# A change to a kernel

A Trainium2 kernel in raw Bass. Each change is traced through the code before it is run; then its result is given, and at the end why.

## The inputs

From the reference program:

~~~python
D_MODEL = 2048
BATCH = 1
SEQ = 256
DEPTH = 2
DEC_BATCH = 8
DEC_SEQ = 4
PAST_LEN = 2048
PAGE_SIZE = 128
N_MIXERS = 2
N_A_LAYERS = (DEPTH + 1) // 2
N_B_LAYERS = DEPTH // 2
A_HEADS = 8
A_DK = D_MODEL // (2 * A_HEADS)
A_DV = D_MODEL // A_HEADS
A_CHUNK = 64
B_EXPAND = 2
B_DINNER = B_EXPAND * D_MODEL
B_HEADDIM = 64
B_HEADS = B_DINNER // B_HEADDIM
B_GROUPS = 8
B_DSTATE = 128
B_DCONV = 4
B_CONV_DIM = B_DINNER + 2 * B_GROUPS * B_DSTATE
B_CHUNK = 128
D_FF = 5632
FFN_CONV = 3
EPS = 1e-6
kernel_name = 'hybrid_mlstm_mamba2_convffn_step'
F32 = jnp.float32
_drawn_inputs = setup_inputs
def setup_inputs(seed: int = 0) -> dict:
    key = jax.random.key(seed)
    ks = iter(jax.random.split(key, 48))
    def nrm(shape, scale):
        return scale * jax.random.normal(next(ks), shape, F32)
    a_cols = 2 * A_HEADS * A_DK + 2 * A_HEADS * A_DV + 2 * A_HEADS
    b_cols = B_DINNER + B_CONV_DIM + B_HEADS
    i_bias = nrm((N_A_LAYERS, A_HEADS), 0.1)
    f_bias = jnp.linspace(3.0, 6.0, A_HEADS, dtype=F32)[None] + nrm((N_A_LAYERS, A_HEADS), 0.1)
    dt0 = jnp.exp(jax.random.uniform(next(ks), (N_B_LAYERS, B_HEADS), F32, math.log(1e-3), math.log(1e-1)))
    b_dt_bias = dt0 + jnp.log(-jnp.expm1(-dt0))
    b_A_log = jnp.log(jax.random.uniform(next(ks), (N_B_LAYERS, B_HEADS), F32, 1.0, 16.0))
    return {
        'x_prompt': nrm((BATCH, SEQ, D_MODEL), 1.0),
        'x_sample': nrm((DEC_BATCH, DEC_SEQ, D_MODEL), 1.0),
        'state_mlstm_C': nrm((N_A_LAYERS, DEC_BATCH, A_HEADS, A_DK, A_DV), 0.3),
        'state_mlstm_n': nrm((N_A_LAYERS, DEC_BATCH, A_HEADS, A_DK), 0.3),
        'state_mlstm_m': nrm((N_A_LAYERS, DEC_BATCH, A_HEADS), 1.0),
        'state_ssm': nrm((N_B_LAYERS, DEC_BATCH, B_HEADS, B_HEADDIM, B_DSTATE), 0.5),
        'state_ssm_conv': nrm((N_B_LAYERS, DEC_BATCH, B_DCONV - 1, B_CONV_DIM), 1.0),
        'state_ffn_conv': nrm((DEPTH, DEC_BATCH, FFN_CONV - 1, 2 * D_FF), 1.0),
        'norm_mix': 1.0 + nrm((DEPTH, D_MODEL), 0.05),
        'norm_ffn': 1.0 + nrm((DEPTH, D_MODEL), 0.05),
        'norm_final': 1.0 + nrm((D_MODEL,), 0.05),
        'a_w_in': nrm((N_A_LAYERS, D_MODEL, a_cols), D_MODEL ** -0.5),
        'a_b_if': jnp.concatenate([i_bias, f_bias], axis=-1),
        'a_w_out': nrm((N_A_LAYERS, A_HEADS * A_DV, D_MODEL), (A_HEADS * A_DV) ** -0.5),
        'b_w_in': nrm((N_B_LAYERS, D_MODEL, b_cols), D_MODEL ** -0.5),
        'b_conv_w': nrm((N_B_LAYERS, B_DCONV, B_CONV_DIM), B_DCONV ** -0.5),
        'b_conv_b': nrm((N_B_LAYERS, B_CONV_DIM), 0.02),
        'b_dt_bias': b_dt_bias,
        'b_A_log': b_A_log,
        'b_D': 1.0 + nrm((N_B_LAYERS, B_HEADS), 0.1),
        'b_norm_w': 1.0 + nrm((N_B_LAYERS, B_DINNER), 0.05),
        'b_w_out': nrm((N_B_LAYERS, B_DINNER, D_MODEL), B_DINNER ** -0.5),
        'f_w_up': nrm((DEPTH, D_MODEL, 2 * D_FF), D_MODEL ** -0.5),
        'f_conv_w': nrm((DEPTH, FFN_CONV, 2 * D_FF), FFN_CONV ** -0.5),
        'f_conv_b': nrm((DEPTH, 2 * D_FF), 0.02),
        'f_w_down': nrm((DEPTH, D_FF, D_MODEL), D_FF ** -0.5),
    }
def setup_inputs(seed=0):
    import zlib
    import numpy as np
    out = dict(_drawn_inputs(seed))
    spreads = {}
    factors = {'f_conv_b': 3.875}
    for name, (base, spread) in spreads.items():
        noise = np.random.default_rng([zlib.crc32(name.encode()), seed]).standard_normal(out[name].shape)
        drawn = base * np.exp(spread * noise) if base else spread * noise
        out[name] = __import__('jax').numpy.asarray(drawn.astype(out[name].dtype))
    for name, factor in factors.items():
        out[name] = (out[name] * factor).astype(out[name].dtype)
    return out
~~~

## The kernel

This version passes the check below. Parts that the changes do not touch are left out, as marked.

~~~python
from contextlib import ExitStack
import numpy as np
import concourse.bass as bass
from concourse import mybir
F32 = mybir.dt.float32
F32R = mybir.dt.float32r
ACT = mybir.ActivationFunctionType
ALU = mybir.AluOpType
P = 128
D_MODEL = 2048
KT = D_MODEL // P
TP, NB, SL = 256, 8, 4
TS = NB * SL
T = TP + TS
A_HEADS, A_DK, A_DV = 8, 128, 256
# ... lines 16 to 18 left out
FT = D_FF // P
FH = FT // 2
# ... lines 21 to 26 stand in the diff
C_AOUT = C_AIN + 6 * A_HEADS
C_F0 = C_AOUT + KT
C_FHALF = 2 * FH + 2 * KT
C_BGATE = C_F0 + 2 * C_FHALF
C_BIN = C_BGATE + 1
C_PART = KT // 2
# ... lines 33 to 37 left out
N_FHALF = 2 * FH + KT
N_BIN = N_F0 + 2 * N_FHALF + 1
# ... lines 40 to 45 left out
ED_BIN = ED_F0 + 2 * KT
ED_F1 = ED_BIN + 4 * KT
def b_place(u, p):
    if not u.terms and u.base in (0, B_GROUPS - 1):
        return 0 if u.base == 0 else 12
    return 4 if p == 1 else 8
class Count:
    def __init__(self, base, *terms):
        self.base, self.terms = base, terms
    def plus(self, n):
        return Count(self.base + n, *self.terms)
    def times(self, n):
        return Count(self.base * n, *[(r, s * n) for r, s in self.terms])
    def add(self, reg, step):
        if isinstance(reg, int):
            return Count(self.base + reg * step, *self.terms)
        return Count(self.base, *self.terms, (reg, step))
    def half(self):
        return Count(self.base // 2, *[(r, s // 2) for r, s in self.terms])
    @property
    def value(self):
        v = self.base
        for r, s in self.terms:
            v = r * s + v
        return v
def wait(eng, sem, count):
    if isinstance(count, int):
        count = Count(count)
    if count.base <= 0:
        return
    eng.wait_ge(sem, count.value)
# ... lines 77 to 80 left out
        self.eng, self.sem, self.n = eng, sem, 0
# ... lines 82 to 89 left out
def trunk(nc, d, o):
    with ExitStack() as ctx:
        def sb(name, shape, dt=F32, stack=ctx):
            return stack.enter_context(nc.sbuf_tensor(name, shape, dt))
        def sem(name):
# ... lines 95 to 98 left out
        w_raw = sb("w_raw", [P, 2, CH])
        w_hi = sb("w_hi", [P, 2, CH], F32R)
        w_lo = sb("w_lo", [P, 2, CH], F32R)
# ... lines 102 to 145 left out
        with ExitStack() as st:
            act_hi = sb("act_hi", [P, FH, T], F32R, st)
            act_lo = sb("act_lo", [P, FH, T], F32R, st)
# ... lines 149 to 152 left out
            f_act = sb("f_act", [P, 2, T], F32, st)
# ... lines 154 to 189 left out
        b_cm = b_rows[:, 1, :].rearrange("p (b x) -> p b x", x=TS + SL)
        b_cm_of = [b_rows[:, 1, TS * b:TS * (b + 1)] for b in range(NB)]
        b_ys = b_rows[:, 2, 0:P]
        b_th = work[:, :, :].rearrange("p a t -> p (a t)")[:, 0:BP]
# ... lines 194 to 201 stand in the diff
        act_own, dve_own, pool_own, pool_passed, pe_passed = map(sem, (
            "act_own", "dve_own", "pool_own", "pool_passed", "pe_passed"))
        squared, sq_added, mean_ready, var_ready, root_ready = map(sem, (
            "squared", "sq_added", "mean_ready", "var_ready", "root_ready"))
        hn_hi_ready, hn_lo_ready, rstd_ready = map(sem, (
            "hn_hi_ready", "hn_lo_ready", "rstd_ready"))
        a_n_in, ga_exp, ga_onep, ga_ln, ga_logs, ga_rows, ga_turned, ga_done = map(sem, (
            "a_n_in", "ga_exp", "ga_onep", "ga_ln", "ga_logs", "ga_rows", "ga_turned", "ga_done"))
        a_sel_ready, a_scores, a_kv0, a_dlog, a_dexp, a_kv0_tok, a_probs, a_v1, a_v1_tok, a_vmask = map(sem, (
            "a_sel_ready", "a_scores", "a_kv0", "a_dlog", "a_dexp", "a_kv0_tok", "a_probs", "a_v1", "a_v1_tok",
            "a_vmask"))
        a_num, a_htmp, a_hhi, a_hlo, a_cupd, a_cadd, a_cp_ready = map(sem, (
            "a_num", "a_htmp", "a_hhi", "a_hlo", "a_cupd", "a_cadd", "a_cp_ready"))
        a_c_in, a_c_out = [sem("a_c_in0"), sem("a_c_in1")], [sem("a_c_out0"), sem("a_c_out1")]
        picks_ready = sem("picks_ready")
        a_cp_out, a_nm_out, a_steps, a_otanh, a_klow, a_yraw, a_ysr, ga_high, ga_low = map(sem, (
            "a_cp_out", "a_nm_out", "a_steps", "a_otanh", "a_klow", "a_yraw", "a_ysr", "ga_high", "ga_low"))
        f_old_in, f_prefix, f_tap0, f_tap1, f_conved, f_gated, f_silu, f_prod, f_ahi, f_alo, f_kept, f_new_out = map(sem, (
            "f_old_in", "f_prefix", "f_tap0", "f_tap1", "f_conved", "f_gated", "f_silu", "f_prod", "f_ahi", "f_alo",
            "f_kept", "f_new_out"))
        gb_exp, gb_onep, gb_ln, gb_logs, gb_rows, gb_turned, gb_done, gb_high, gb_low = map(sem, (
            "gb_exp", "gb_onep", "gb_ln", "gb_logs", "gb_rows", "gb_turned", "gb_done", "gb_high", "gb_low"))
        b_old_in, b_prefix, b_tap0, b_taps, b_conved, b_tanh, b_silu, b_kept, b_new_out, b_ztanh, b_zready = map(sem, (
            "b_old_in", "b_prefix", "b_tap0", "b_taps", "b_conved", "b_tanh", "b_silu", "b_kept", "b_new_out",
            "b_ztanh", "b_zready"))
        b_cbx, b_cbx_out, b_xt_out, b_xs, b_xs_out, b_bmask, b_selr, b_rowsr, b_dlog, b_dexp, b_wts, b_xwr = map(sem, (
            "b_cbx", "b_cbx_out", "b_xt_out", "b_xs", "b_xs_out", "b_bmask", "b_selr", "b_rowsr", "b_dlog", "b_dexp",
            "b_wts", "b_xwr"))
        gb_faded, gb_spread, b_cmr, b_yraw, b_ysr, b_gsum = map(sem, (
            "gb_faded", "gb_spread", "b_cmr", "b_yraw", "b_ysr", "b_gsum"))
        b_yst, b_decayed, b_sadd, b_spr, b_yg, b_gsq, b_gms, b_gvar, b_groot, b_gn, b_ghi, b_glo = map(sem, (
            "b_yst", "b_decayed", "b_sadd", "b_spr", "b_yg", "b_gsq", "b_gms", "b_gvar", "b_groot", "b_gn", "b_ghi",
            "b_glo"))
        b_s_in, b_sT_in, b_s_out, b_sp_out, b_steps, b_xhigh, b_xlow, b_blow = map(sem, (
            "b_s_in", "b_sT_in", "b_s_out", "b_sp_out", "b_steps", "b_xhigh", "b_xlow", "b_blow"))
        def packed(ap):
            return ap[:, TP:T].rearrange("p (b l) -> p b l", l=SL)
        def f_samples(ap):
            return ap[:, TP + 2:FP].rearrange("p (b l) -> p b l", l=SL + 2)
# ... lines 241 to 247 left out
        N_CONSTS = 16 * len(CONSTS)
        block = ctx.enter_context(nc.Block())
# ... lines 250 to 256 stand in the diff
            for n in range(4):
                sp.dma_start(x[:, 4 * n:4 * n + 4, :], d["x"][:, 4 * n:4 * n + 4, :]).then_inc(x_in[n], 16)
            load(Count(1), d["wa_in"][0], CH)
            for tile, name in CONSTS:
                sp.dma_start(tile[:], d[name]).then_inc(consts_in, 16)
            sp.dma_start(a_n[:], d["a_n"]).then_inc(a_n_in, 16)
# ... lines 263 to 296 left out
            b_in(Count(7), Count(C_BIN + 86))
            b_out(Count(2), Count(C_BIN + 96))
            b_out(Count(3), Count(C_BIN + 104))
            ffn(C_F1, d["wf_up1"], d["wf_down1"])
# ... lines 301 to 309 stand in the diff
                    end = last and k == len(tiles) - 1
# ... lines 311 to 316 stand in the diff
                return nc.tensor.matmul(out, lhs, rhs, start=start, stop=stop, skip_group_check=True)
            def project(c, taken, bank):
                wait(pe, proj_taken, taken)
                gemm(c, bank, hn_hi, hn_lo, range(KT))
            def norm(k):
                wait(pe, sq_added, KT * (k + 1))
                mm(ps[:, M0, 0:T], mean_mat[:], sumsq[:]).then_inc(mean_ready, 1)
# ... lines 324 to 336 left out
            def a_mix(u, p, j):
                q, k, v0, v1 = (a_io[:, p, n, :] for n in range(4))
                if j == 0:
                    wait(pe, a_sel_ready, u.plus(1))
                    wait(pe, proj_taken, u.times(6).plus(1 + 4))
# ... lines 342 to 410 left out
            def out_chunk(c, n0, m, added, hi, lo, tiles, ready=None, ready_at=None):
                for e in range(2):
                    wait(pe, res_added, added.plus(e - 3))
                    gemm(c, (n0 + 2 * m + e) % 4, hi, lo, tiles, at=8 * e, done=e == 1,
                         each=(lambda k: wait(pe, ready, ready_at[k])) if ready is not None and e == 0 else None)
# ... lines 416 to 425 left out
            out_part(Count(C_AOUT + C_PART), N_AOUT, Count(KT), a_out_hi, a_out_lo, range(8, KT), a_hlo, range(9, KT + 1))
            def ffn(layer, c0, n0, ea0, ed0, k):
                def up_four(h, i, first=False):
                    for j in range(4):
                        wait(pe, proj_taken, Count(ea0 + j - 3).add(h, 2 * FH).add(i, 4))
                        c, bank = Count(c0 + j).add(h, C_FHALF).add(i, 4), (n0 + j) % 4
                        if first and j == 0:
                            first_project(c, bank, k)
                            norm(k)
                        else:
                            gemm(c, bank, hn_hi, hn_lo, range(KT))
                def down_four(h, i, order):
                    for n, (j, q) in enumerate(order):
                        if q == 0:
                            wait(pe, res_added, Count(ed0 + j - 3).add(h, KT).add(i, 4))
                        elif order is FIRST_DOWN and j == 0:
                            wait(pe, f_alo, Count(layer * FT + FH).add(h, FH))
                        gemm(Count(c0 + 2 * FH + n).add(h, C_FHALF).add(i, 8), (n0 + 2 * FH + j) % 4,
                             act_hi, act_lo, range(q * FH // 2, (q + 1) * FH // 2), q == 0, q == 1)
                def half(h, done):
                    with pe.Fori(0, FH // 2 - done) as i:
                        up_four(h, i if done == 0 else i + done)
                    wait(pe, f_alo, Count(layer * FT + FH // 2).add(h, FH))
# ... lines 449 to 530 left out
            def b_group(u, p, c, mixed):
                for j in range(10):
                    wait(pe, proj_taken, u.times(10).plus(EA_BIN + j - 3))
# ... lines 534 to 540 left out
                        gate_columns_b()
            b_out = b_out_hi, b_out_lo
            b_group(Count(0), 0, Count(C_BIN), None)
            b_group(Count(1), 1, Count(C_BIN + 10), Count(0))
            with pe.Fori(0, 2) as i:
                for n in range(2):
                    b_group(Count(2 + n, (i, 2)), n, Count(C_BIN + 20 + 10 * n, (i, C_BTURN)), Count(1 + n, (i, 2)))
                out_part(Count(C_BIN + 40, (i, C_BTURN)), N_BIN, Count(ED_BIN, (i, KT)), *b_out, range(4, 12), b_glo,
                         [Count(4 + k + 1, (i, 8)) for k in range(8)])
            b_group(Count(6), 0, Count(C_BIN + 76), Count(5))
            b_group(Count(7), 1, Count(C_BIN + 86), Count(6))
            for j in range(10):
                if j < C_PART:
                    out_chunk(Count(C_BIN + 96 + j), N_BIN, j, Count(ED_BIN + 2 * KT + 2 * j), *b_out, range(4, 12),
# ... lines 555 to 559 left out
            norm(4)
        @block.scalar
# ... lines 562 to 571 stand in the diff
            def input_high(k, t):
                A(hn_hi[:, t, :], x[:, t, :], ACT.Copy, scale=norm_w[:, k, t:t + 1] if isinstance(t, int)
                  else norm_w[:, k, bass.ds(t, 1)]).then_inc(hn_hi_ready, 1)
            def new_tile(buf, t, added, sq, k):
                wait(act, res_added, added)
                wait(act, sq_added, sq.plus(-1))
                A(work[:, buf, :], x[:, t.value, :], ACT.Square).then_inc(squared, 1)
                if k is not None:
                    input_high(k, t.value)
            def down(c0, tiles_done, sq0, last=False, k=None):
                def pair(i, tail):
                    for j in range(2):
# ... lines 584 to 614 stand in the diff
                    act.wait_ge(proj_taken, 1)
                    A(a_rows[0:8, 0, :], a_rows[0:8, 0, :], ACT.Identity, bias=a_small[:, 0:1])
# ... lines 617 to 622 left out
                if j == 4:
# ... lines 624 to 629 left out
                    A(a_two[0:8, 0, T:T + TS], a_rows[0:8, 8, TP:T], ACT.Copy).then_inc(ga_high, 1)
            def gate_columns():
                act.wait_ge(ga_turned, 1)
                cols = ps[:, M1, 0:48].rearrange("p (n b h) -> p n h b", n=2, b=3)
                A(a_acol[:, :, 0:2], cols[:, 0, :, 0:2], ACT.Copy)
                A(a_wcol[:, :, 0:2], cols[:, 1, :, 0:2], ACT.Copy)
                A(a_acol[0:TS, :, 2], cols[0:TS, 0, :, 2], ACT.Copy)
                A(a_wcol[0:TS, :, 2], cols[0:TS, 1, :, 2], ACT.Copy).then_inc(ga_done, 1)
                act.wait_ge(ga_done, 1)
            def a_post(u, p, j):
                if j >= 4:
                    wait(act, proj_taken, u.times(6).plus(1 + j + 1))
                    A(a_io[:, p, j, :], a_io[:, p, j, :], ACT.Tanh, scale=0.5).then_inc(a_otanh, 1)
            def a_mix(u, p, j):
                h = u.value
                if j == 1:
# ... lines 646 to 656 left out
                    A(a_vt[0:TS, 2, 0:P], ps[0:TS, M3, 2 * P:3 * P], ACT.Copy).then_inc(a_kv0_tok, 1)
# ... lines 658 to 667 left out
                if j == 3:
                    for e in range(2):
                        wait(act, a_htmp, u.times(2).plus(e + 1))
                        A(a_out_hi[:, u.times(2).plus(e).value, :], a_h[:, e, :], ACT.Copy).then_inc(a_hhi, 1)
                if j == 4:
                    wait(act, a_cupd, u.times(4).plus(1))
                    wait(act, a_cp_out, u.times(16))
                    A(a_nnew[:, h, 0:1], ps[:, M3, A_DV:A_DV + 1], ACT.Copy)
                    A(a_cp[:], ps[:, M3, 0:A_DV], ACT.Copy).then_inc(a_cp_ready, 1)
            def a_head(u, p, mixed):
# ... lines 678 to 691 stand in the diff
                    a_head(Count(2 + n, (i, 2)), n, Count(1 + n, (i, 2)))
# ... lines 693 to 699 stand in the diff
                def half(h):
                    last = layer == 1 and h == 1
                    def pair(i, par, first_pair=False):
                        m = Count(first // 2 + par).add(h, FH).add(i, 2)
                        for j in range(2):
# ... lines 705 to 711 stand in the diff
                                wait(act, f_conved, m.times(2).plus(1 + 4 * (layer + 1)))
                                wait(act, f_alo, m.plus(-1))
                                gate, th = f_u[:, 2 * par, :], f_act[:, par, :]
                                A(th[:, 0:TP], gate[:, 0:TP], ACT.Tanh)
                                A(packed(th), f_samples(gate)[:, :, 0:SL], ACT.Tanh).then_inc(f_gated, 1)
                            wait(act, proj_taken, n.plus(ea0 + 1))
# ... lines 718 to 725 stand in the diff
                    with act.Fori(0, FH // 2 - (h == 0)) as i:
                        for par in range(2):
                            pair(i + 1 if h == 0 else i, par)
                    down(Count(c0 + 2 * FH).add(h, C_FHALF), Count(ed0).add(h, KT),
                         Count(KT * (k + 1)) if h == 1 else None, last, 2 if layer == 0 and h == 1 else None)
# ... lines 731 to 738 stand in the diff
                    own.link(A(b_rows[0:64, 1, :], b_rows[0:64, 1, :], ACT.Identity, bias=b_small[:, 0:1]))
# ... lines 740 to 745 left out
                if j == 8:
                    act.wait_ge(gb_logs, 1)
                    A(b_nac2[0:64, :], b_rows[0:64, 0, :], ACT.Copy).then_inc(gb_high, 1)
# ... lines 749 to 766 left out
            def b_first_tap(u, p, j):
                wait(act, proj_taken, u.times(10).plus(EA_BIN + j + 1))
# ... lines 769 to 785 left out
            def b_mix(u, p, j):
                if j == 1:
# ... lines 788 to 796 left out
                    A(b_bt[0:TS, 2, :], ps[0:TS, M1, 2 * P:3 * P], ACT.Copy).then_inc(b_cbx_out, 1)
                if j in (2, 4, 6, 8):
# ... lines 799 to 811 left out
                    A(b_x3[TS:2 * TS, :], b_xw[0:TS, 2, :], ACT.Copy).then_inc(b_xhigh, 1)
                if j in (3, 5, 7, 9):
# ... lines 814 to 817 left out
                    A(b_sp[:], ps[:, M3, 0:P], ACT.Copy).then_inc(b_spr, 1)
                    wait(act, b_yg, n.plus(1))
                    A(b_io[:, p, 2 + k, :], b_io[:, p, 6 + k, :], ACT.Square).then_inc(b_gsq, 1)
            def b_group_norm(u, p):
                wait(act, b_gvar, u.plus(1))
                A(b_r[:], b_r[:], ACT.Sqrt).then_inc(b_groot, 1)
                for k in range(4):
                    wait(act, b_gn, u.times(4).plus(k + 1))
# ... lines 826 to 842 stand in the diff
                for n in range(2):
                    b_group(Count(2 + n, (i, 2)), n, Count(C_BIN + 20 + 10 * n, (i, C_BTURN)), Count(1 + n, (i, 2)))
                out_part(Count(C_BIN + 40, (i, C_BTURN)))
            b_group(Count(6), 0, Count(C_BIN + 76), Count(5))
# ... lines 847 to 855 stand in the diff
            norm(4)
        @block.vector
        def _(dve):
# ... lines 859 to 868 stand in the diff
                if between is not None:
                    between()
                wait(dve, root_ready, k + 1)
                V.reciprocal(rstd[:], rstd[:]).then_inc(rstd_ready, 1)
                wait(dve, rstd_ready, k + 1)
            def input_low(k, t):
# ... lines 875 to 877 left out
                STT(hn_lo[:, t, :], x[:, t, :], w, hn_hi[:, t, :].bitcast(F32), ALU.mult, ALU.subtract).then_inc(hn_lo_ready, 1)
            def down(c0, n0, last=False, k=None):
                def four(i, tail, order=DOWN):
                    for n, (j, q) in enumerate(order):
                        ahead = tail and j == 3
                        if q == 1:
                            wait(dve, chunk_done, c0.plus(n + 1).add(i, 8))
# ... lines 885 to 917 stand in the diff
            TS_(gate_taps, gate_taps, 0.5, None, ALU.mult)
# ... lines 919 to 921 left out
            TT(fold[:], fold[:], ident[:, 3 * TS:P], ALU.add)
# ... lines 923 to 929 stand in the diff
                if j == 0:
# ... lines 931 to 943 left out
                if j == 5:
# ... lines 945 to 948 left out
                    TT(a_two[32:40, 0, T:T + TS], row(8)[:, TP:T], high[:, 0, T:T + TS], ALU.subtract).then_inc(ga_low, 1)
                if j == 2:
# ... lines 951 to 960 left out
                    V.tensor_copy(a_mnew[:, 1:], packed(row(7))[:, :, SL - 1]).then_inc(ga_logs, 1)
# ... lines 962 to 965 left out
            def a_mix(u, p, j):
                h = u.value
                q = a_io[:, p, 0, TP:T]
                if j == 1:
# ... lines 970 to 972 left out
                    STT(a_dec[0:TS, TP + P:SC], ps[0:TS, M1, TP:T], a_acol[0:TS, h, 2:3], future[0:TS, TP + P:SC],
                        ALU.subtract, ALU.max).then_inc(a_dlog, 1)
# ... lines 975 to 982 left out
                if j == 2:
                    wait(dve, a_v1_tok, u.plus(1))
                    TT(a_k3[2 * TS:3 * TS, :], a_kw[0:TS, 2, :], a_k3[0:TS, :].bitcast(F32), ALU.subtract)
                    TT(a_v3[TS:2 * TS, :], a_vt[0:TS, 2, :], a_v3[0:TS, :].bitcast(F32), ALU.subtract).then_inc(a_klow, 1)
                    wait(dve, a_otanh, u.times(2).plus(2))
                    a_link(u, 3, TS_(a_io[:, p, 4:6, :], a_io[:, p, 4:6, :], 0.5, 0.5, ALU.mult, ALU.add))
                if j == 3:
# ... lines 990 to 997 left out
                    for e in range(2):
                        n = u.times(2).plus(e)
                        wait(dve, a_hhi, n.plus(1))
                        TT(a_out_lo[:, n.value, :], a_h[:, e, :], a_out_hi[:, n.value, :].bitcast(F32),
                           ALU.subtract).then_inc(a_hlo, 1)
# ... lines 1003 to 1022 left out
            def a_take(u, p, j):
# ... lines 1024 to 1026 left out
                wait(dve, chunk_done, c.plus(1))
                STT(a_io[:, p, j, :], ps[:, c.base % 4, 0:T], A_DK ** -0.5 if j == 1 else 1.0, rstd[:], ALU.mult,
                    ALU.mult).then_inc(proj_taken, 1)
            def a_head(u, p, mixed):
                for j in range(6):
# ... lines 1032 to 1038 stand in the diff
                    a_take(u, p, j)
# ... lines 1040 to 1052 stand in the diff
                    a_head(Count(2 + n, (i, 2)), n, Count(1 + n, (i, 2)))
            for j in range(C_PART):
# ... lines 1055 to 1058 left out
            def ffn(layer, c0, n0, ea0, k):
                first = 2 * FT * layer
# ... lines 1061 to 1069 left out
                for s in range(4):
                    V.memset(f_pad[:, s, 0:2], 0.0).then_inc(f_conved, 1)
                def half(h):
                    last = layer == 1 and h == 1
                    def pair(i, par, first_pair=False):
                        m = Count(first // 2 + par).add(h, FH).add(i, 2)
                        for j in range(2):
                            s = 2 * par + j
                            n = Count(s).add(h, 2 * FH).add(i, 4)
# ... lines 1079 to 1092 stand in the diff
                                STT(prod[:, 0:TP], prod[:, 0:TP], 1.0, g[:, 0:TP], ALU.add, ALU.mult)
                                STT(packed(prod), packed(prod), 1.0, f_samples(g)[:, :, 0:SL], ALU.add,
                                    ALU.mult).then_inc(f_silu, 1)
                            wait(dve, proj_taken, n.plus(ea0 + 1))
                            wait(dve, f_tap0, n.plus(first + 1))
                            w = lambda tap: f_conv[:, layer, n.value, tap:tap + 1]
                            STT(f_u[:, s, 0:FP - 2], f_pad[:, s, 1:FP - 1], w(1), f_u[:, s, 0:FP - 2], ALU.mult,
                                ALU.add).then_inc(f_tap1, 1)
# ... lines 1101 to 1113 stand in the diff
                    with dve.Fori(0, FH // 2 - (h == 0)) as i:
                        for par in range(2):
                            pair(i + 1 if h == 0 else i, par)
# ... lines 1117 to 1122 left out
            for s in range(2):
                V.memset(b_pad[:, s, 0:3], 0.0).then_inc(b_conved, 1)
# ... lines 1125 to 1133 stand in the diff
                    dve.wait_ge(gb_exp, 1)
                    TS_(brow(3), brow(2), 1.0, None, ALU.add).then_inc(gb_onep, 1)
# ... lines 1136 to 1146 left out
                if j == 9:
                    dve.wait_ge(gb_high, 1)
                    TT(b_nac2[64:P, :], b_rows[0:64, 0, :], b_nac2[0:64, :].bitcast(F32), ALU.subtract).then_inc(gb_low, 1)
                    dve.wait_ge(gb_faded, 1)
                    TT(b_spread.rearrange("p (h b) -> p h b", b=NB), head_ident[0:64, :].unsqueeze(2).to_broadcast([64, 64, NB]),
                       b_ea4[:, 0, SL - 1:TS:SL].unsqueeze(1).to_broadcast([64, 64, NB]), ALU.mult).then_inc(gb_spread, 1)
                if j == 7:
                    own.link(TS_(b_rows[0:64, 2, 0:TP], b_rows[0:64, 0, 0:TP], -1.0, b_rows[0:64, 0, TP - 1:TP], ALU.mult, ALU.add))
                    end = packed(brow(0))[:, :, SL - 1:SL].to_broadcast([64, NB, SL])
                    TT(packed(brow(2)), end, packed(brow(0)), ALU.subtract).then_inc(gb_logs, 1)
            def b_take(u, p, c, j):
                wait(dve, chunk_done, c.plus(j + 1))
                src = ps[:, (N_BIN + 10 * p + j) % 4, 0:T]
                if j < 6:
                    wait(dve, b_prefix, u.times(6).plus(j + 1))
                    TT(b_pad[:, j % 2, 3:3 + TP], src[:, 0:TP], rstd[:, 0:TP], ALU.mult)
                    TT(b_samples(b_pad[:, j % 2, :])[:, :, 3:], packed(src), packed(rstd), ALU.mult).then_inc(proj_taken, 1)
                else:
                    TT(b_io[:, p, j, :], src, rstd[:], ALU.mult).then_inc(proj_taken, 1)
            def b_post(u, p, j):
                n = u.times(6).plus(j)
                if j < 6:
                    wait(dve, proj_taken, u.times(10).plus(EA_BIN + j + 1))
# ... lines 1170 to 1218 left out
            def b_weights(u, j):
                if j in (2, 4, 6, 8):
# ... lines 1221 to 1225 left out
                    TT(b_x3[2 * TS:3 * TS, :], b_xw[0:TS, 2, :], b_x3[0:TS, :].bitcast(F32), ALU.subtract).then_inc(b_xlow, 1)
# ... lines 1227 to 1240 left out
            def b_group_norm(u, p):
# ... lines 1242 to 1245 left out
                for k in range(4):
# ... lines 1247 to 1253 left out
                    TT(b_out_lo[:, t, :], work[:, k % 2, :], b_out_hi[:, t, :].bitcast(F32),
                       ALU.subtract).then_inc(b_glo, 1)
            def b_group(u, p, c, mixed):
                for j in range(10):
                    mixes, even = mixed is not None and j < 9, j % 2 == 1
# ... lines 1259 to 1265 stand in the diff
                        b_mix(mixed, 1 - p, 1)
                    if mixes and not even:
                        b_outputs(mixed, 1 - p, j + 1)
# ... lines 1269 to 1279 stand in the diff
                for n in range(2):
                    b_group(Count(2 + n, (i, 2)), n, Count(C_BIN + 20 + 10 * n, (i, C_BTURN)), Count(1 + n, (i, 2)))
                out_part(Count(C_BIN + 40, (i, C_BTURN)), N_BIN)
            b_group(Count(6), 0, Count(C_BIN + 76), Count(5))
            b_group(Count(7), 1, Count(C_BIN + 86), Count(6))
            for j in range(10):
# ... lines 1286 to 1298 stand in the diff
            norm(4)
            for t in range(KT):
                STT(x[:, t, :], x[:, t, :], norm_w[:, 4, t:t + 1], rstd[:], ALU.mult, ALU.mult).then_inc(y_ready, 1)
        @block.gpsimd
        def _(pool):
            G = nc.gpsimd
            own = Own(pool, pool_own)
            def until(sem, count):
                wait(pool, sem, count)
# ... lines 1308 to 1313 left out
            def residual(norms, sq0, used=None, layer=None):
# ... lines 1315 to 1317 left out
                if layer is not None:
                    mixed_out(layer)
                    pool.dma_start(f_old[:], d["f_old"][layer]).then_inc(f_old_in, 16)
# ... lines 1321 to 1341 left out
            def a_mix(u, p, j):
                if j == 0:
                    until(a_v1, u)
                    G.tensor_copy(a_sel[:], a_pick[:, bass.ds(u.value, 1)].to_broadcast([P, P])).then_inc(a_sel_ready, 1)
                if j == 1 and not (u.base == A_HEADS - 1 and not u.terms):
                    nxt = u.plus(1)
                    until(a_c_out[1 - p], nxt.half().times(16))
                    pool.dma_start(a_c[:, 1 - p, :, :], d["a_c"][nxt.value]).then_inc(a_c_in[1 - p], 16)
# ... lines 1350 to 1371 left out
            def ffn(layer, k):
                first = 2 * FT * layer
# ... lines 1374 to 1601 left out
~~~

## The check

Each version is built for the chip and then run in the instruction-level simulator with its race detector on. The run must end, and the outputs must be finite and agree with the reference within bounds. A version can fail by a data race, a semaphore race, a deadlock, NaN or inf, wrong values, a read of memory that it has not written, or a refusal by the build. The simulator fills memory that was never written with NaN and refuses most reads of bytes that still belong to an earlier tile. The race detector takes semaphore waits and drains, with what follows from them, as order. Queue order serves between TensorE's matmuls and transposes, except in the row-tile case below; on another engine it does not order a compute instruction's write after an earlier compute instruction's read, whatever the distance. It also counts as data races, when nothing orders them, two engines on one PSUM bank and 32-partition quadrant, reads included; two matmuls from different row tiles of one tiling mode into one bank and quadrant; and two Pool instructions in which different Q7 cores both read or both write the same 16 partitions, the cores being counted from each operand's start partition. A wait on an engine's compute instruction covers its earlier compute instructions. Most reads of SBUF or PSUM bytes last written under another tensor's name are refused, padding included.

## Change 1, to the kernel above

~~~diff
--- before.py
+++ after.py
@@ -21,6 +21,7 @@
 EPS = 1e-6
 BIG = 1e30
 CH = 16 * P
+FRONT = CH // 2
 DCH = FH // 2 * P
 SC = TP + P + TS
 C_AIN = 1
@@ -194,8 +195,8 @@
         ps = ctx.enter_context(nc.psum_tensor("ps", [P, 8, 512], F32))
         M0, M1, M2, M3 = 4, 5, 6, 7
         raw_landed = [sem("raw_landed0"), sem("raw_landed1")]
-        w_high, w_low, chunk_done, proj_taken, res_added = map(sem, (
-            "w_high", "w_low", "chunk_done", "proj_taken", "res_added"))
+        w_high, w_low, front_done, chunk_done, proj_taken, res_added = map(sem, (
+            "w_high", "w_low", "front_done", "chunk_done", "proj_taken", "res_added"))
         consts_in, norm_w_in, y_ready, y_stored = map(sem, (
             "consts_in", "norm_w_in", "y_ready", "y_stored"))
         x_in = [sem(f"x_in{n}") for n in range(4)]
@@ -250,7 +251,7 @@
         @block.sync
         def _(sp):
             def load(c, src, cols):
-                wait(sp, w_low, c.plus(-1))
+                wait(sp, w_low, c.plus(-1).times(2))
                 sp.dma_start(w_raw[:, c.base % 2, 0:cols], src).then_inc(raw_landed[c.base % 2], 16)
             sp.dma_start(norm_w[:], d["norm_w"]).then_inc(norm_w_in, 16)
             load(Count(0), d["wa_gate"][0], CH)
@@ -301,9 +302,12 @@
         @block.tensor
         def _(pe):
             def gemm(c, bank, hi, lo, tiles, first=True, last=True, each=None, at=0, done=True):
-                wait(pe, w_low, c.plus(1))
+                if at == 0:
+                    wait(pe, w_low, c.times(2).plus(1))
                 s, out = c.base % 2, ps[:, bank, 0:T]
                 for k, t in enumerate(tiles):
+                    if at + k == FRONT // P:
+                        wait(pe, w_low, c.times(2).plus(2))
                     if each is not None:
                         each(k)
                     col = slice((at + k) * P, (at + k + 1) * P)
@@ -311,6 +315,8 @@
                     nc.tensor.matmul(out, w_hi[:, s, col], hi[:, t, :], start=first and k == 0, stop=False)
                     nc.tensor.matmul(out, w_hi[:, s, col], lo[:, t, :], start=False, stop=False)
                     m = nc.tensor.matmul(out, w_lo[:, s, col], hi[:, t, :], start=False, stop=end)
+                    if at + k == FRONT // P - 1:
+                        m.then_inc(front_done, 1)
                 if done:
                     m.then_inc(chunk_done, 1)
             def mm(out, lhs, rhs, start=True, stop=True):
@@ -562,10 +568,13 @@
         def _(act):
             own = Own(act, act_own)
             A = nc.scalar.activation
-            def split(c, cols=CH):
+            def front(c):
                 wait(act, raw_landed[c.base % 2], c.half().plus(1).times(16))
+                wait(act, front_done, c.plus(-1))
+                A(w_hi[:, c.base % 2, 0:FRONT], w_raw[:, c.base % 2, 0:FRONT], ACT.Copy).then_inc(w_high, 1)
+            def back(c, cols=CH):
                 wait(act, chunk_done, c.plus(-1))
-                A(w_hi[:, c.base % 2, 0:cols], w_raw[:, c.base % 2, 0:cols], ACT.Copy).then_inc(w_high, 1)
+                A(w_hi[:, c.base % 2, FRONT:cols], w_raw[:, c.base % 2, FRONT:cols], ACT.Copy).then_inc(w_high, 1)
             def norm(k):
                 wait(act, var_ready, k + 1)
                 A(rstd[:], rstd[:], ACT.Sqrt).then_inc(root_ready, 1)
@@ -584,31 +593,38 @@
                         for q in range(2):
                             ahead = tail and j == 1
                             if not (ahead and last):
-                                split(c0.plus(j * 2 + q + 2).add(i, 4), CH if ahead else DCH)
-                        if sq0 is not None:
-                            new_tile(j, Count(j).add(i, 2), tiles_done.plus(j + 1).add(i, 2), sq0.plus(j).add(i, 2), k)
+                                back(c0.plus(j * 2 + q + 2).add(i, 4), CH if ahead else DCH)
+                            if q == 1 and sq0 is not None:
+                                new_tile(j, Count(j).add(i, 2), tiles_done.plus(j + 1).add(i, 2), sq0.plus(j).add(i, 2), k)
+                            if not (last and tail and 2 * j + q > 0):
+                                front(c0.plus(j * 2 + q + 3).add(i, 4))
                 with act.Fori(0, KT // 2 - 1) as i:
                     pair(i, False)
                 pair(KT // 2 - 1, True)
             def out_part(c, added=None, sq=None, k=None):
                 with act.Fori(0, C_PART // 2) as i:
                     for m in range(2):
-                        split(c.plus(m + 2).add(i, 2))
+                        back(c.plus(m + 2).add(i, 2))
                         for e in range(2):
                             if k is not None:
                                 t = Count(2 * m + e, (i, 4))
                                 new_tile(e, t, t.plus(added + 1), t.plus(sq), k)
-            split(Count(0))
+                        front(c.plus(m + 3).add(i, 2))
+            front(Count(0))
+            back(Count(0))
             act.wait_ge(norm_w_in, 16)
             for t in range(KT):
                 act.wait_ge(x_in[t // 4], 16)
                 input_high(0, t)
-            split(Count(1))
+            front(Count(1))
+            back(Count(1))
             for t in range(KT):
                 wait(act, sq_added, t - 1)
                 A(work[:, t % 2, :], x[:, t, :], ACT.Square).then_inc(squared, 1)
                 if t == KT // 2:
-                    split(Count(2))
+                    front(Count(2))
+                    back(Count(2))
+            front(Count(3))
             act.wait_ge(consts_in, N_CONSTS)
             def gates(j):
                 if j == 0:
@@ -678,14 +694,16 @@
                 for j in range(6):
                     if mixed is not None:
                         a_mix(mixed, 1 - p, j)
-                    split(u.times(6).plus(C_AIN + j + 2))
+                    back(u.times(6).plus(C_AIN + j + 2))
                     if mixed is None:
                         if j == 0:
                             norm(0)
                         gates(j)
                     a_post(u, p, j)
+                    if mixed is None and j == 5:
+                        gate_columns()
+                    front(u.times(6).plus(C_AIN + j + 3))
             a_head(Count(0), 0, None)
-            gate_columns()
             a_head(Count(1), 1, Count(0))
             with act.Fori(0, 3) as i:
                 for n in range(2):
@@ -693,7 +711,8 @@
             for j in range(C_PART):
                 if j < 6:
                     a_mix(Count(7), 1, j)
-                split(Count(C_AOUT + j + 2))
+                back(Count(C_AOUT + j + 2))
+                front(Count(C_AOUT + j + 3))
             out_part(Count(C_AOUT + C_PART), KT, KT, 1)
             def ffn(layer, c0, ea0, ed0, k):
                 first = 2 * FT * layer
@@ -705,7 +724,7 @@
                             s = 2 * par + j
                             n = Count(s).add(h, 2 * FH).add(i, 4)
                             c = Count(c0 + s).add(h, C_FHALF).add(i, 4)
-                            split(c.plus(2))
+                            back(c.plus(2))
                             if first_pair and j == 0:
                                 norm(k)
                             if j == 1:
@@ -718,8 +737,10 @@
                             w = lambda tap: f_conv[:, layer, n.value, tap:tap + 1]
                             A(f_u[:, s, 0:FP - 2], f_pad[:, s, 0:FP - 2], ACT.Identity, bias=w(3),
                               scale=w(0)).then_inc(f_tap0, 1)
-                        wait(act, f_prod, m.plus(1))
-                        A(act_hi[:, Count(par).add(i, 2).value, :], f_act[:, par, :], ACT.Copy).then_inc(f_ahi, 1)
+                            if j == 1:
+                                wait(act, f_prod, m.plus(1))
+                                A(act_hi[:, Count(par).add(i, 2).value, :], f_act[:, par, :], ACT.Copy).then_inc(f_ahi, 1)
+                            front(c.plus(3))
                     if h == 0:
                         pair(0, 0, True)
                         pair(0, 1)
@@ -731,8 +752,9 @@
                 half(0)
                 half(1)
             ffn(0, C_F0, EA_F0, ED_F0, 1)
-            split(Count(C_BGATE + 2))
+            back(Count(C_BGATE + 2))
             norm(2)
+            front(Count(C_BGATE + 3))
             def gates_b(j):
                 if j == 5:
                     wait(act, proj_taken, EA_BGATE + 1)
@@ -826,17 +848,20 @@
                     A(b_out_hi[:, b_place(u, p) + k, :], work[:, k % 2, :], ACT.Copy).then_inc(b_ghi, 1)
             def b_group(u, p, c, mixed):
                 for j in range(10):
-                    split(c.plus(j + 2))
+                    back(c.plus(j + 2))
                     b_first_tap(u, p, j)
                     if mixed is not None and j < 9:
                         b_mix(mixed, 1 - p, j + 1)
                     b_tanh_of(u, j)
                     if mixed is None:
                         gates_b(j)
+                    if j < 9:
+                        front(c.plus(j + 3))
                 if mixed is None:
                     gate_columns_b()
                 else:
                     b_group_norm(mixed, 1 - p)
+                front(c.plus(9 + 3))
             b_group(Count(0), 0, Count(C_BIN), None)
             b_group(Count(1), 1, Count(C_BIN + 10), Count(0))
             with act.Fori(0, 2) as i:
@@ -847,9 +872,11 @@
             b_group(Count(7), 1, Count(C_BIN + 86), Count(6))
             for j in range(10):
                 if j < C_PART:
-                    split(Count(C_BIN + 96 + j + 2))
+                    back(Count(C_BIN + 96 + j + 2))
                 if j < 9:
                     b_mix(Count(7), 1, j + 1)
+                if j < C_PART:
+                    front(Count(C_BIN + 96 + j + 3))
             b_group_norm(Count(7), 1)
             out_part(Count(C_BIN + 104), ED_BIN + 3 * KT, 3 * KT, 3)
             ffn(1, C_F1, EA_F1, ED_F1, 3)
@@ -859,10 +886,15 @@
             own = Own(dve, dve_own)
             V = nc.vector
             STT, TT, TS_ = V.scalar_tensor_tensor, V.tensor_tensor, V.tensor_scalar
-            def split(c, cols=CH):
-                wait(dve, w_high, c.plus(1))
+            def low_part(c, cols):
                 s = c.base % 2
-                TT(w_lo[:, s, 0:cols], w_raw[:, s, 0:cols], w_hi[:, s, 0:cols].bitcast(F32), ALU.subtract).then_inc(w_low, 1)
+                TT(w_lo[:, s, cols], w_raw[:, s, cols], w_hi[:, s, cols].bitcast(F32), ALU.subtract).then_inc(w_low, 1)
+            def front(c):
+                wait(dve, w_high, c.times(2).plus(1))
+                low_part(c, slice(0, FRONT))
+            def back(c, cols=CH):
+                wait(dve, w_high, c.times(2).plus(2))
+                low_part(c, slice(FRONT, cols))
             def norm(k, between=None):
                 wait(dve, mean_ready, k + 1)
                 TS_(rstd[:], ps[:, M0, 0:T], EPS, None, ALU.add).then_inc(var_ready, 1)
@@ -885,33 +917,39 @@
                             t = Count(j).add(i, 4).value
                             TT(x[:, t, :], x[:, t, :], ps[:, (n0 + j) % 4, 0:T], ALU.add).then_inc(res_added, 1)
                         if not (ahead and last):
-                            split(c0.plus(n + 2).add(i, 8), CH if ahead else DCH)
+                            back(c0.plus(n + 2).add(i, 8), CH if ahead else DCH)
                         if q == 1 and k is not None:
                             input_low(k, Count(j).add(i, 4))
+                        if not (last and tail and n >= 5):
+                            front(c0.plus(n + 3).add(i, 8))
                 four(0, False, FIRST_DOWN)
                 with dve.Fori(0, KT // 4 - 2) as i:
                     four(i + 1, False)
                 four(KT // 4 - 1, True)
-            def out_chunk(c, n0, m, t, k=None, then=None):
+            def out_chunk(c, n0, m, t, k=None, then=None, ahead=True):
                 wait(dve, chunk_done, c.plus(1))
                 for e in range(2):
                     xt = x[:, t.plus(e).value, :]
                     TT(xt, xt, ps[:, (n0 + 2 * m + e) % 4, 0:T], ALU.add).then_inc(res_added, 1)
                 if then is not None:
                     then()
-                split(c.plus(2))
+                back(c.plus(2))
                 for e in range(2):
                     if k is not None:
                         input_low(k, t.plus(e))
+                if ahead:
+                    front(c.plus(3))
             def out_part(c, n0, k=None):
                 with dve.Fori(0, C_PART // 2) as i:
                     for m in range(2):
                         out_chunk(c.plus(m).add(i, 2), n0, m, Count(2 * m, (i, 4)), k)
-            split(Count(0))
+            front(Count(0))
+            back(Count(0))
             dve.wait_ge(norm_w_in, 16)
             for t in range(KT):
                 input_low(0, Count(t))
-            split(Count(1))
+            front(Count(1))
+            back(Count(1))
             dve.wait_ge(consts_in, N_CONSTS)
             TS_(b_conv[:], b_conv[:], 0.5, None, ALU.mult)
             gate_taps = f_conv[:].rearrange("p l (t two) k -> p l t two k", two=2)[:, :, :, 0, :]
@@ -923,7 +961,9 @@
             TT(a_pick[:], ident[:, 0:8], ident[:, TS:TS + 8], ALU.add).then_inc(picks_ready, 1)
             V.memset(a_dec[:], 0.0)
             V.memset(a_two[:].bitcast(F32), 0.0).then_inc(ga_high, 1)
-            split(Count(2))
+            front(Count(2))
+            back(Count(2))
+            front(Count(3))
             row = lambda n: a_rows[0:8, n, :]
             m0 = a_small[:, 2:2 + NB]
             def gates(j):
@@ -1032,7 +1072,7 @@
                     if mixed is not None:
                         a_mix(mixed, 1 - p, j)
                     if mixed is None and j == 0:
-                        split(Count(C_AIN + 2))
+                        back(Count(C_AIN + 2))
                         norm(0)
                         TT(a_rows[0:8, 0, :], ps[0:8, 0, 0:T], rstd[0:8, :], ALU.mult)
                         TT(a_rows[0:8, 1, :], ps[32:40, 0, 0:T], rstd[32:40, :], ALU.mult).then_inc(proj_taken, 1)
@@ -1040,13 +1080,16 @@
                     if mixed is not None and j == 2:
                         a_evict(mixed)
                     if not (mixed is None and j == 0):
-                        split(u.times(6).plus(C_AIN + j + 2))
+                        back(u.times(6).plus(C_AIN + j + 2))
                     if mixed is None:
                         gates(j)
+                    if not (mixed is None and j == 5):
+                        front(u.times(6).plus(C_AIN + j + 3))
             a_head(Count(0), 0, None)
             dve.wait_ge(ga_done, 1)
             dve.wait_ge(a_n_in, 16)
             own.link(V.memset(a_rows[:, 0, :], 0.0))
+            front(Count(C_AIN + 8))
             a_head(Count(1), 1, Count(0))
             with dve.Fori(0, 3) as i:
                 for n in range(2):
@@ -1079,14 +1122,14 @@
                             c = Count(c0 + s).add(h, C_FHALF).add(i, 4)
                             ahead = first_pair and j == 0
                             if ahead:
-                                norm(k, lambda: split(c.plus(2)))
+                                norm(k, lambda: back(c.plus(2)))
                             wait(dve, chunk_done, c.plus(1))
                             wait(dve, f_prefix, n.plus(first + 1))
                             src = ps[:, (c0 + s) % 4, 0:T]
                             TT(f_pad[:, s, 2:2 + TP], src[:, 0:TP], rstd[:, 0:TP], ALU.mult)
                             TT(f_samples(f_pad[:, s, :])[:, :, 2:], packed(src), packed(rstd), ALU.mult).then_inc(proj_taken, 1)
                             if not ahead:
-                                split(c.plus(2))
+                                back(c.plus(2))
                             g, v, prod = f_u[:, 2 * par, :], f_u[:, 2 * par + 1, :], f_act[:, par, :]
                             if j == 1:
                                 wait(dve, f_gated, m.plus(1))
@@ -1101,13 +1144,15 @@
                             wait(dve, f_tap1, n.plus(first + 1))
                             STT(f_u[:, s, 0:FP - 2], f_pad[:, s, 2:FP], w(2), f_u[:, s, 0:FP - 2], ALU.mult,
                                 ALU.add).then_inc(f_conved, 1)
-                        wait(dve, f_silu, m.plus(1))
-                        wait(dve, f_conved, m.times(2).plus(2 + 4 * (layer + 1)))
-                        TT(prod[:, 0:TP], prod[:, 0:TP], v[:, 0:TP], ALU.mult)
-                        TT(packed(prod), packed(prod), f_samples(v)[:, :, 0:SL], ALU.mult).then_inc(f_prod, 1)
-                        wait(dve, f_ahi, m.plus(1))
-                        t = Count(par).add(i, 2).value
-                        TT(act_lo[:, t, :], f_act[:, par, :], act_hi[:, t, :].bitcast(F32), ALU.subtract).then_inc(f_alo, 1)
+                            if j == 1:
+                                wait(dve, f_silu, m.plus(1))
+                                wait(dve, f_conved, m.times(2).plus(2 + 4 * (layer + 1)))
+                                TT(prod[:, 0:TP], prod[:, 0:TP], v[:, 0:TP], ALU.mult)
+                                TT(packed(prod), packed(prod), f_samples(v)[:, :, 0:SL], ALU.mult).then_inc(f_prod, 1)
+                                wait(dve, f_ahi, m.plus(1))
+                                t = Count(par).add(i, 2).value
+                                TT(act_lo[:, t, :], f_act[:, par, :], act_hi[:, t, :].bitcast(F32), ALU.subtract).then_inc(f_alo, 1)
+                            front(c.plus(3))
                     if h == 0:
                         pair(0, 0, True)
                         pair(0, 1)
@@ -1125,9 +1170,10 @@
             V.memset(b_cb[:], 0.0)
             V.memset(b_dec[:], 0.0)
             V.memset(b_xdt[:, 2, :], 0.0)
-            split(Count(C_BGATE + 2))
+            back(Count(C_BGATE + 2))
             norm(2)
             TT(b_rows[0:64, 1, :], ps[0:64, (N_BIN - 1) % 4, 0:T], rstd[0:64, :], ALU.mult).then_inc(proj_taken, 1)
+            front(Count(C_BGATE + 3))
             brow = lambda n: b_rows[0:64, n, :] if n < 3 else b_tmp[:, n - 3, :]
             def gates_b(j):
                 if j == 5:
@@ -1259,7 +1305,7 @@
                     b_take(u, p, c, j)
                     if mixes and even:
                         b_mix(mixed, 1 - p, j + 1)
-                    split(c.plus(j + 2))
+                    back(c.plus(j + 2))
                     if mixes and even:
                         b_weights(mixed, j + 1)
                     if mixes and j == 0:
@@ -1269,11 +1315,14 @@
                     b_post(u, p, j)
                     if mixed is None:
                         gates_b(j)
+                    if j < 9:
+                        front(c.plus(j + 3))
                 if mixed is None:
                     dve.wait_ge(gb_done, 1)
                     own.link(V.memset(b_rows[:, 1, :], 0.0))
                 else:
                     b_group_norm(mixed, 1 - p)
+                front(c.plus(9 + 3))
             b_group(Count(0), 0, Count(C_BIN), None)
             b_group(Count(1), 1, Count(C_BIN + 10), Count(0))
             with dve.Fori(0, 2) as i:
@@ -1286,13 +1335,15 @@
                 if j % 2 == 1 and j < 9:
                     b_mix(Count(7), 1, j + 1)
                 if j < C_PART:
-                    out_chunk(Count(C_BIN + 96 + j), N_BIN, j, Count(2 * j))
+                    out_chunk(Count(C_BIN + 96 + j), N_BIN, j, Count(2 * j), ahead=False)
                 if j % 2 == 1 and j < 9:
                     b_weights(Count(7), j + 1)
                 if j == 0:
                     b_mix(Count(7), 1, 1)
                 if j % 2 == 0:
                     b_outputs(Count(7), 1, j + 1)
+                if j < C_PART:
+                    front(Count(C_BIN + 96 + j + 3))
             b_group_norm(Count(7), 1)
             out_part(Count(C_BIN + 104), N_BIN, 3)
             ffn(1, C_F1, N_F1, EA_F1, 3)
~~~

### Trace

1. The hunks in order.
- Constants: `FRONT = CH // 2`, which is 1024 columns (8 tiles of 128).
- Semaphores: new `front_done`.
- Sync `load`: waits on `w_low` at `2(c-1)`.
- PE `gemm`: waits `w_low` at `2c+1` when `at == 0` and at `2c+2` at tile 8; increments `front_done` at tile 7.
- ACT: `split` becomes `front`/`back`, both incrementing `w_high`. It is re-placed in `down`, `out_part`, startup, `a_head` (with `gate_columns` moved in), the A output loop, `pair`, the B gate, `b_group` and the last B loop.
- DVE: the same with `low_part` and `w_low`. `out_chunk` gains `ahead`; the product tail of `pair` moves under `j == 1`; a `front` follows the `ga_done` wait.

2. Slot counts. Each chunk gives two `w_high` and two `w_low`. ACT startup runs front 0, back 0, front 1, back 1, front 2, back 2, front 3, then `a_head` runs back(3), front(4). DVE has the same order. Is `w_raw` overwritten early? `load(c)` needs `w_low >= 2(c-1)`, which means both halves of chunks 0..c-2 were read by DVE, and DVE followed ACT through `w_high`. For c=2 that is 2, for c=3 it is 4. That protects the slot. The same wait keeps the increments of `raw_landed[c%2]` separate.

3. Can `front(c)` overwrite `w_hi` while PE reads it? `wait(act, front_done, c.plus(-1))` requires chunks 0..c-2 to have finished tiles 0..7. The back columns wait for `chunk_done >= c-1`. DVE's write of `w_lo` inherits both through `w_high`. The DVE read of the old `w_hi` precedes `w_low`, which PE waited on before those matmuls. Ordered.

4. `gemm` forms. Full chunk: `at=0`, 16 tiles, `front_done` at k=7, second wait at k=8. Down chunk: DCH = 11·128 = 1408, so `back` covers 1024:1408 and k runs to 10. Output chunk: e=0 has `at=0`, 8 tiles, and its last matmul increments `front_done` with `done` false. e=1 has `at=8`, and k=0 takes the `2c+2` wait. No matmul carries both increments. The body of `first_project` is left out.

5. Last down on ACT. At i=7 (the tail) backs are c0+30 and c0+31; the only front is n=0, c0+31. On DVE, four(3): n=4 gives c0+24+4+3 = c0+31, and n≥5 is skipped. These agree. When not last, both engines end with front(c0+34), and the following section opens with back(c0+34).

6. The new obligation. `front(c+3)` at the end of step c waits for `front_done >= c+2`, so PE must have finished the front of chunk c+1. Formerly `split(c+2)` asked only for chunk c. Anything PE needs before the front of c+1 must therefore sit ahead of `front(c+3)` on ACT and DVE. Each placement is tested for that.

7. Startup and `a_head(0)`. front(3) needs chunks 0 and 1 at their fronts; the inputs and squares are issued earlier. At j=5 ACT issues `gate_columns()` then front(9), which needs chunk 7's front. DVE skips its front at j=5 and issues `front(Count(C_AIN + 8))`, also 9, after `ga_done`. No wait crosses backwards there. PE's interleaving of `a_mix` with `project` is mostly left out, so that place remains unproved.

8. A output loop. At j=7 front(C_AOUT+10) needs the front of C_AOUT+8, whose tiles 8..15 want `a_hlo` up to 16. DVE produces head 7's `a_hlo` in `a_mix` at j=3, before j=7. That dependency is met.

9. `pair`. The product, `f_ahi` and `f_alo` now precede `front(c.plus(3))` at j=1. The first down chunk's front may want `f_alo` of the latest pairs, and they are issued by then.

10. `b_group`, middle. For group 3, c = C_BIN+30. At j=8, front(c+11) needs the front of C_BIN+39, the group's own last projection. The j=9 front is held back until after `b_group_norm(mixed, 1 - p)`. It is front(C_BIN+42), needing the front of C_BIN+40, an output chunk waiting for `b_glo` 5..12, i.e. through group 2. The norm of group 2 comes first, so this place works.

11. Last B loop, ACT, j from 0 to 9. For j=0: back(C_BIN+98), `b_mix(…, 1)`, front(C_BIN+99), needing the front of chunk +97. For j=6: front(+105) needs chunk +103 minus one step: 96+6+3-2 = 103, so the front of +103. For j=7: back(+105) needs chunk +103 complete, then `b_mix(…, 8)`, then `front(Count(C_BIN + 96 + j + 3))` = front(+106), which waits for `front_done >= C_BIN+105`, the front of chunk +104.

12. What does chunk +104 need? Chunks +96..+103 use `range(4, 12)`. `b_place` puts group 7 at tile 12, so its four tiles (12..15) are absent from those. The last output run starts at +104, where ACT and DVE call `out_part(Count(C_BIN + 104), …)`; chunks +104..+111 are the only ones left before the second feed-forward, so they must contract over group 7. In `out_chunk`, e=0 contracts over all eight tiles at `at=0`, and its final matmul is the one with `at+k == 7`. So `front_done` for +104 comes after group 7's tiles are consumed. The exact PE call is in lines left out, but group 7's output has no other home.

13. Who writes those tiles? `b_out_hi` comes from ACT `b_group_norm(Count(7), 1)`, and `b_out_lo` with `b_glo` from the DVE one. Both stand after the loop. `b_mix(Count(7), 1, 9)` on ACT and `b_outputs(Count(7), 1, 9)` on DVE stand at j=8, also later than the j=7 front.

14. The cycle. ACT at j=7 stops on `front_done`. PE cannot finish +104's front without group 7's normalised output. ACT cannot reach `b_group_norm` past its stopped wait. DVE stops too: its j=7 `front` needs `w_high >= 2(C_BIN+106)+1`, which ACT never posts. Could timing avoid it? No: every edge is a wait or in-order issue, and `front_done` has exactly one increment per chunk, so no spare count can satisfy it.

15. Weighing. The buffer guards of steps 2 to 4 hold, and no earlier race is visible. The `if j < C_PART: front(...)` at j=7 asks for a chunk that depends on work placed after it, on every schedule. The forecast is that the simulator stops with ACT, DVE and PE waiting on one another near the end of the second mixer.

Verdict before the run: it deadlocks (chance of passing: 4 in 100).

### Result

The version failed with a data race.

~~~text
PsumBankConflict: PSUM bank conflict (core 0): PE WRITE(ps) and the earlier DVE READ(ps) both use PSUM bank 1, partitions 0-31, and nothing orders them: the earlier instruction is DVE instruction #512 and engine PE is only synchronized with DVE instructions through #511.
Prior Instruction I-16101 : DVE TensorTensor out=[dt.float32@x_set:R[DVE_tmp_16108][[4608, 128], [1, 288]]] in=[dt.float32@x_set:R[DVE_tmp_16108][[4608, 128], [1, 288]], dt.float32@ps_set+512:[[4096, 128], [1, 288]]] op=AluOpType.add  update:S[res_added]++1
Current Instruction I-2978 :  PE Matmult wait:S[hn_lo_ready]>=17 out=[dt.float32@ps_set+512:[[4096, 128], [1, 288]]] in=[dt.float32r@hn_hi_set:[[4608, 128], [1, 288]], dt.float32r@w_hi_set+2048:[[4096, 128], [1, 128]]] start_tensor_calc=True stop_tensor_calc=False tile_size=(128, 128) tile_position=(0, 0) 
~~~

## Trying a fix

PE's first matmul of chunk 65, `C_F0` (`hn_lo_ready>=17`, `w_hi_set+2048`, bank 1), is unordered after DVE's #512, the residual add reading bank 1. Output chunk 63 used bank 1 for its `e=0` half. Formerly `split(65)` followed chunk 63's adds, so PE's `w_low` wait covered them. Now `w_low >= 131` means `front(65)`, issued after chunk 62: DVE through #511. The line at fault is `wait(pe, w_low, c.times(2).plus(1))`. PE has to wait for the add, number `ed0 - 3`; waiting there keeps the early fronts. `ffn(1)` and the two output-to-projection turns of B have the same gap and get the same wait. Separately, steps 11 to 14 hold: `front(C_BIN + 106)` must follow `b_group_norm(Count(7), 1)` on ACT and DVE.

~~~diff
--- before.py
+++ after.py
@@ -437,4 +437,5 @@
                         c, bank = Count(c0 + j).add(h, C_FHALF).add(i, 4), (n0 + j) % 4
                         if first and j == 0:
+                            wait(pe, res_added, ed0 - 3)
                             first_project(c, bank, k)
                             norm(k)
@@ -550,8 +551,10 @@
             b_group(Count(1), 1, Count(C_BIN + 10), Count(0))
             with pe.Fori(0, 2) as i:
+                wait(pe, res_added, Count(ED_BIN - 3, (i, KT)))
                 for n in range(2):
                     b_group(Count(2 + n, (i, 2)), n, Count(C_BIN + 20 + 10 * n, (i, C_BTURN)), Count(1 + n, (i, 2)))
                 out_part(Count(C_BIN + 40, (i, C_BTURN)), N_BIN, Count(ED_BIN, (i, KT)), *b_out, range(4, 12), b_glo,
                          [Count(4 + k + 1, (i, 8)) for k in range(8)])
+            wait(pe, res_added, ED_BIN + 2 * KT - 3)
             b_group(Count(6), 0, Count(C_BIN + 76), Count(5))
             b_group(Count(7), 1, Count(C_BIN + 86), Count(6))
@@ -876,7 +879,8 @@
                 if j < 9:
                     b_mix(Count(7), 1, j + 1)
-                if j < C_PART:
+                if j < C_PART - 1:
                     front(Count(C_BIN + 96 + j + 3))
             b_group_norm(Count(7), 1)
+            front(Count(C_BIN + 106))
             out_part(Count(C_BIN + 104), ED_BIN + 3 * KT, 3 * KT, 3)
             ffn(1, C_F1, EA_F1, ED_F1, 3)
@@ -1343,7 +1347,8 @@
                 if j % 2 == 0:
                     b_outputs(Count(7), 1, j + 1)
-                if j < C_PART:
+                if j < C_PART - 1:
                     front(Count(C_BIN + 96 + j + 3))
             b_group_norm(Count(7), 1)
+            front(Count(C_BIN + 106))
             out_part(Count(C_BIN + 104), N_BIN, 3)
             ffn(1, C_F1, N_F1, EA_F1, 3)
~~~

Each new wait counts through the `e=0` add of the seventh output chunk, the last reader of the bank about to be written; DVE reaches it without the waiting projection. The moved `front` keeps both engines' chunk order, front 106 before back 106. `ED_F0` being `2 * KT` is likely, from the neighbouring counts. The main risk is an order among left-out PE mixer lines that also leaned on the later `w_low`, or another cycle in the B groups. Chance of passing: 74 in 100.

The patched version deadlocked.

~~~text
DeadlockException: Deadlock detected!
simulate(): machine quiescent with 52 timeline(s) still parked — deadlock:
  core 0 I-13007: parked on SemWait { wait: SyncWait { sync_type: semaphore, id: 107, ant_name: Some("res_added"), wait_mode: sem_ge_reg, wait_value: None, wait_reg: Some("Activation_tmp_13003") }, receive_overhead_ns: 4 }
  core 0 I-16919: parked on SemWait { wait: SyncWait { sync_type: semaphore, id: 102, ant_name: Some("w_high"), wait_mode: sem_ge_imm, wait_value: Some(379), wait_reg: None }, receive_overhead_ns: 7 }
  core 0 I-16921: parked on DeviceAcquire { device: Engine { engine: DVE, component: WAIT_STAGE }, role: OTHER, parts: DeviceParts { mask: 65535, mode: 0 } }
  core 0 I-16923: parked on DeviceAcquire { device: Engine { engine: DVE, component: WAIT_STAGE }, role: OTHER, parts: DeviceParts { mask: 65535, mode: 0 } }
[cut]
~~~

### A second try, on top of the first

The first fault is gone: the bank conflict no longer shows, and a fault it hid does. DVE waits for `w_high` 379 = 2·189 + 1, which is `front(189)`. With `C_F0` 65 and `C_FHALF` 76, the second half's down chunks start at 185, so this is DVE's step `n = 1`, `front(c0 + 4)`. The ACT wait on `res_added` with a register fits `new_tile` for tile 0; the message is cut. In `down`, ACT places `new_tile` after `back` and before that same `front`. `FIRST_DOWN`, likely, adds tile 0 only at `n = 2`, which DVE cannot reach. Formerly `split(c0 + 4)` came after that add. The patch has ACT issue its front before `new_tile` outside the tail; in the tail, the next projection's front may need the tiles, so the order stays.

~~~diff
--- before.py
+++ after.py
@@ -598,7 +598,9 @@
                             if not (ahead and last):
                                 back(c0.plus(j * 2 + q + 2).add(i, 4), CH if ahead else DCH)
+                            if not tail:
+                                front(c0.plus(j * 2 + q + 3).add(i, 4))
                             if q == 1 and sq0 is not None:
                                 new_tile(j, Count(j).add(i, 2), tiles_done.plus(j + 1).add(i, 2), sq0.plus(j).add(i, 2), k)
-                            if not (last and tail and 2 * j + q > 0):
+                            if tail and not (last and 2 * j + q > 0):
                                 front(c0.plus(j * 2 + q + 3).add(i, 4))
                 with act.Fori(0, KT // 2 - 1) as i:
~~~

Outside the tail, ACT's `front` now waits only for its raw data and for PE's next down chunk, whose banks depend on adds DVE has already issued. DVE passes step 1, adds tile 0 and frees `new_tile`; `input_low` then finds its high part. The order and number of `w_high` increments are unchanged. The risk lies later: the B groups have not yet been shown to run, and left-out mixer waits may close another cycle. Chance of passing: 73 in 100.

The patched version passed the check.

The run confirms that the version ends in order and with right values; it was not run on a chip. It cures both reported faults. Outside the tail, ACT's squares in `down` now start after the next front, and `front(C_BIN + 106)` comes later. The first forecast's "Each new wait counts through the `e=0` add of the seventh output chunk" fails for `Count(ED_BIN - 3, (i, KT))` at i = 0, which counts feed-forward adds. The `FIRST_DOWN` order was guessed, and the value of `ED_F0` stands in left-out lines; neither the `ED_BIN` waits nor the moved fronts were tested alone.

## Why change 1 failed

Before the change, the weight wait also freed PSUM: `gemm` waited for the whole `split(c)`, and DVE issued that after both adds of chunk c-2. The `proj_taken` wait says nothing of these adds, and the last output chunk waits at most for `added.plus(e-3)`, one add short.

The deciding rule is the PSUM page's in the Trainium skill: two engines on one bank and quadrant need order. The same page says TensorE writing against a VectorE read raises `PSUM_COLLISION` with wrong data. A chip would be harmed whenever DVE lagged enough; how often that would happen was not measured.

The second fault falls under the rule for in-order engines. If one engine's wait is met only by a later instruction of another, nothing the other needs first may stand behind that wait. `new_tile` needs DVE's add, and DVE needed the ACT `front` behind it.

The trace in hindsight. Step 3 tested the moved weight waits only for `w_hi` and `w_lo`, and step 6 asked only what `front(c+3)` newly waits for. No step asked what the old, later `w_low` increment had protected besides weights. Step 4 passed over the bank written after `wait(pe, w_low, c.times(2).plus(1))`, and step 15 then said "no earlier race is visible". The printed DVE `out_chunk` shows `front(c.plus(3))` ahead of the next chunk's adds.

Step 5 compared which fronts ACT and DVE issue in `down`, but only near its end, and not what stands before them at its start. Step 6 then said that each placement is tested, but no later step returned to `down`. There ACT's `new_tile` waits on `res_added` ahead of a front that DVE wants one step earlier than the old `split`. The order `FIRST_DOWN` is left out, but the name in DVE's `four(0, False, FIRST_DOWN)` marks the place as one to question.

The deadlock of steps 11 to 14 never showed in a run: the race ended the first run before it, and the first patch had already moved the fronts when the next run was made. The patched version does not have it: both engines leave out the j=7 front by `if j < C_PART - 1:` and issue `front(Count(C_BIN + 106))` after `b_group_norm(Count(7), 1)`. The reasoning of those steps rests on the printed code except for the PE call of the last output run, which is left out and which step 12 inferred; no run tested it alone.

To carry over. When a wait is split so that a consumer may start on an earlier increment, list everything the old increment's place in its engine's order covered, PSUM bank reuse included. Recheck this where one kind of chunk hands its banks to another. Then, for each wait on the earlier increment, check that the engine giving it is not held before it by a wait that only the waiting engine's later work can meet.
